# A change to a kernel

A Trainium2 kernel in raw Bass. Each change is traced through the code before it is run; then its result is given, and at the end why.

## The inputs

From the reference program:

~~~python
D_MODEL = 1024
BATCH = 1
SEQ = 256
DEPTH = 2
CHUNK = 64
EPS = 1e-6
NEG_INF = -1e30
HEAD_DIM = 64
N_Q_HEADS = 8
N_KV_HEADS = 2
Q_WIDTH = N_Q_HEADS * HEAD_DIM
KV_WIDTH = N_KV_HEADS * HEAD_DIM
WINDOW = 128
WINDOW_CHUNKS = WINDOW // CHUNK
ROPE_THETA = 500000.0
ROT_DIM = HEAD_DIM // 4
LRU_WIDTH = D_MODEL // 2
LRU_BLOCKS = 8
LRU_BLOCK = LRU_WIDTH // LRU_BLOCKS
CONV_WIDTH = 4
LRU_C = 8.0
IN_SPLITS = (Q_WIDTH, Q_WIDTH + KV_WIDTH, Q_WIDTH + 2 * KV_WIDTH, Q_WIDTH + 2 * KV_WIDTH + LRU_WIDTH)
IN_WIDTH = Q_WIDTH + 2 * KV_WIDTH + 2 * LRU_WIDTH
MIX_WIDTH = Q_WIDTH + LRU_WIDTH
SSM_GROUP = 16
SSM_GROUPS = D_MODEL // SSM_GROUP
SSM_STATE = 64
DT_MIN = 0.001
DT_MAX = 0.1
N_GROUPS = 4
EXPERTS_PER_GROUP = 4
N_EXPERTS = N_GROUPS * EXPERTS_PER_GROUP
TOP_K = 2
D_FF_EXPERT = 512
N_AB = (DEPTH + 1) // 2
N_C = DEPTH // 2
kernel_name = "hybrid_swa_rglru_s5_hmoe_block"
~~~

The reference program's inputs, by name, type and shape:

~~~text
x: float32 [1, 256, 1024]
c: float32 [1, 1024]
positions: int32 [1, 256]
ada_w: float32 [2, 1024, 6144]
ada_b: float32 [2, 6144]
norm_mix_g: float32 [2, 1024]
norm_ffn_g: float32 [2, 1024]
ab_w_in: float32 [1, 1024, 1792]
ab_sinks: float32 [1, 8]
ab_conv_w: float32 [1, 4, 512]
ab_conv_b: float32 [1, 512]
ab_gate_a_w: float32 [1, 8, 64, 64]
ab_gate_a_b: float32 [1, 512]
ab_gate_x_w: float32 [1, 8, 64, 64]
ab_gate_x_b: float32 [1, 512]
ab_lambda: float32 [1, 512]
ab_w_out: float32 [1, 1024, 1024]
s5_a_re: float32 [1, 64, 64]
s5_a_im: float32 [1, 64, 64]
s5_log_dt: float32 [1, 64]
s5_b_re: float32 [1, 64, 64, 16]
s5_b_im: float32 [1, 64, 64, 16]
s5_c_re: float32 [1, 64, 16, 64]
s5_c_im: float32 [1, 64, 16, 64]
s5_d: float32 [1, 64, 16]
s5_glu_w: float32 [1, 1024, 2048]
s5_glu_b: float32 [1, 2048]
moe_wg: float32 [2, 1024, 4]
moe_bg: float32 [2, 4]
moe_we: float32 [2, 1024, 4, 4]
moe_be: float32 [2, 4, 4]
moe_w1: float32 [2, 16, 1024, 512]
moe_w3: float32 [2, 16, 1024, 512]
moe_w2: float32 [2, 16, 512, 1024]
final_g: float32 [1024]
~~~

## The kernel

This version passes the check below. Parts that the changes do not touch are left out, as marked.

~~~python
from contextlib import ExitStack
import concourse.bass as bass
from concourse import mybir
F32 = mybir.dt.float32
I32 = mybir.dt.int32
ALU = mybir.AluOpType
ACT = mybir.ActivationFunctionType
AX = mybir.AxisListType
P = 128
D = 1024
T = 256
NB = T // P
KD = D // P
HALF = 512
CHUNK = 64
HEAD = 64
NQ, NKV = 8, 2
ROT = HEAD // 4
RH = ROT // 2
LRU = 512
LT = LRU // P
CONV = 4
IN_W = NQ * HEAD + 2 * NKV * HEAD + 2 * LRU
NG, EPG = 4, 4
NR = NG + NG * EPG
# ... lines 26 to 28 left out
SCALE = HEAD ** -0.5
ROPE_THETA = 500000.0
STATE, CH = 64, 16
NQT = 32
# ... lines 33 to 36 left out
SLOTS = 6
SLOT = 4096
ASLOTS = 2
ASLOT = 2048
N_WIN, N_WOUT, N_GLU = 4, 2, 4
PER_GROUP = 3 * EPG
N_MOE = NG * PER_GROUP
ADA_BASE = N_WIN + N_WOUT + N_MOE
GLU_BASE = ADA_BASE + 2
MOE_BASE = (N_WIN + N_WOUT, GLU_BASE + N_GLU)
ORDER = [("w1", 0), ("w3", 0), ("w1", 1), ("w3", 1), ("w2", 0), ("w1", 2), ("w3", 2), ("w2", 1),
# ... lines 48 to 54 stand in the diff
SH_M, SC_M, G_M, SH_F, SC_F, G_F = range(6)
PRIMED = dict.fromkeys(('he_ready', 'y_dve', 'heT_ready', 'y_act', 'sil_ready'), 1)
ROWS = {}
_at = 0
for _name, _n in (("mix0", KD), ("ffn0", KD), ("mix1", KD), ("ffn1", KD), ("s5d", KD),
                  ("conv_w", CONV * LT), ("conv_b", LT), ("ga_b", LT), ("gx_b", LT), ("lam", LT)):
    ROWS[_name] = (_at, _n)
    _at += _n
# ... lines 63 to 76 left out
def build(nc, a, out):
    ctx = ExitStack()
    with ctx:
        def sb(name, shape, dt=F32):
            return ctx.enter_context(nc.sbuf_tensor(name, shape, dt))
        sems = {}
        def S(name):
            if name not in sems:
                sems[name] = ctx.enter_context(nc.semaphore(name))
            return sems[name]
        ring = sb("ring", [P, SLOTS, SLOT])
        x = sb("x", [P, NB, D])
        xhat = sb("xhat", [P, NB, D])
        hT = sb("hT", [P, KD, T])
        yg = sb("yg", [P, NG, D])
# ... lines 92 to 94 left out
        before = sb("before", [P, P])
# ... lines 96 to 110 left out
        s5c = sb("s5c", [P, 9, NQT])
        work = sb("work", [P, WORK])
        PS = ctx.enter_context(nc.psum_tensor("PS", [P, 8, HALF], F32))
        bank = [PS[:, i, :] for i in range(8)]
# ... lines 115 to 127 left out
        rows = yg[0:N_ROWS, 0, 0:P]
        crow = yg[0:KD, 0, P:2 * P]
        brow = yg[0:6 * KD, 1, 0:2 * P].rearrange("r (l p) -> r l p", l=2)
        o = W0
        qkv = w3(o, NB, 768); o += NB * 768
        qT = w3(o, 4, T); o += 4 * T
        kT = w3(o, NKV, T); o += NKV * T
        xr = w3(o, LT, T); o += LT * T
        xc = w3(o, LT, T); o += LT * T
        gate = w3(o, LT, T); o += LT * T
        gaw = w3(o, 2, LT, P); o += 2 * LT * P
        rope = w3(o, 8, NB * RH); o += 8 * NB * RH
        rq = w3(o, 4, 10 * RH); o += 4 * 10 * RH
        smx = w3(o, 5, NB * NQ); o += 5 * NB * NQ
        sink = w3(o, NQ); o += NQ
# ... lines 143 to 156 stand in the diff
        he = w3(o, 2, HALF); o += 2 * HALF
        heT = w3(o, HALF); o += HALF
        gfrow = w3(o, D); o += D
        Et = w3(o, 2, NQT * 8)
        ca_t = w3(o, 2, HALF)
        stage = w3(o, HALF); o += HALF
        rtmp = w3(o, HALF); o += HALF
        assert o <= T0, o
        MTMP = 0
        hg_lo = hT[:, :, :].rearrange("p k t -> p (k t)").rearrange("p (k n) -> p k n", n=HALF)
        hg_hi = yg[:, 2:4, :].rearrange("p a (k n) -> p (a k) n", n=HALF)
# ... lines 168 to 195 left out
        E2 = w3(o, 2, NQT, 16)
        E1 = w3(o + 2 * NQT * 16, 2, NQT, 8)
        Ew = w3(o + 3 * NQT * 16, 5, NQT)
        Bl = w3(o, 2, NQT, CH)
        s5i = w3(o + 2 * NQT * CH, 3, P); o += 2 * KD * P
        assert o == WORK
        s5r = yg[:, 2:4, :].rearrange("p a (r n) -> p (a r) n", n=P)
# ... lines 203 to 218 left out
        TABLES = ((2, 0, 0, 6), (2, 0, 1, 7), (2, 1, 0, 4), (2, 1, 1, 5),
# ... lines 220 to 224 left out
        BATCHES = ((0, ADA_FIRST), (ADA_FIRST, ADA_EARLY), (ADA_EARLY, ADA_ALL))
# ... lines 226 to 229 left out
        def col(name, k):
            at, n = ROWS[name]
# ... lines 232 to 239 left out
        def loaded(eng, n, i=None):
# ... lines 241 to 243 left out
            eng.wait_ge(S(f"loaded{n % SLOTS}"), v if i is None else v + i * (16 * PER_GROUP // SLOTS))
        def u3(n, c=HALF):
            return ring[:, n % SLOTS, :].rearrange("p (k c) -> p k c", c=c)
# ... lines 247 to 256 left out
        def _(sp_):
            reader = {0: ("q_ps", 2), 1: ("xr_ps", 1), 2: ("gate_ps", 1), 3: ("gate_ps", 2), 4: ("m_ps", 3),
                      5: ("m_ps", 4)}
            reader.update({ADA_BASE + j: ("ada_used", ADA_ALL - 1 + j) for j in range(2)})
            reader.update({GLU_BASE + j: ("glu_ps", 4 * (j // 2) + 3 + j % 2) for j in range(N_GLU)})
            signal = {"w1": "a_ps", "w3": "b_ps", "w2": "y_ps"}
            def free_slot(n):
                m = n - SLOTS
                if m < 0:
                    return
                if m in reader:
                    sp_.wait_ge(S(reader[m][0]), reader[m][1])
                else:
                    L = int(m >= MOE_BASE[1])
                    w, e = ORDER[(m - MOE_BASE[L]) % PER_GROUP]
                    sp_.wait_ge(S(signal[w]), 16 * L + EPG * ((m - MOE_BASE[L]) // PER_GROUP) + e + 1)
            def send(n, src, c, width):
                free_slot(n)
                sp_.dma_start(u3(n, c)[:, :, 0:width], src).then_inc(S(f"loaded{n % SLOTS}"), 16)
            def send_expert(L, j, group):
                w, e = ORDER[j]
                sp_.dma_start(u3(MOE_BASE[L] + j, D if w == "w2" else FF), moe_src(L, w, group * EPG + e)).then_inc(
                    S(f"loaded{(MOE_BASE[L] + j) % SLOTS}"), 16)
            def send_ada(u):
                earlier = [m for m in range(u) if ADA_SLOT[m] == ADA_SLOT[u]]
                if earlier:
                    sp_.wait_ge(S("ada_used"), earlier[-1] + 1)
                c0 = u % A_UNITS * HALF
                sp_.dma_start(ada_unit(u), ada_v[u // A_UNITS, :, :, c0:c0 + HALF]).then_inc(
                    S(f"ada_slot_{ADA_SLOT[u]}"), 16)
            win = a["ab_w_in"][0].rearrange("(k p) n -> p k n", p=P)
            for u in range(ADA_FIRST):
                send_ada(u)
            for j in range(N_WIN):
                w = min(HALF, IN_W - j * HALF)
                if j == 3:
# ... lines 293 to 318 stand in the diff
                        for j in range(SLOTS):
                            w, e = ORDER[j + (0 if half == 0 else SLOTS)]
                            sp_.wait_ge(S(signal[w]), 16 * L + e + 1 + i * EPG)
                            send_expert(L, j + (SLOTS if half == 0 else 0), i + half)
                for j in range(SLOTS, PER_GROUP):
                    free_slot(n0 + (NG - 1) * PER_GROUP + j)
                    send_expert(L, j, NG - 1)
                sp_.wait_ge(S("over_known"), L + 1)
                n_over = sp_.value_load(rti[0:1, 0:1], min_val=0, max_val=T)
                grp = sp_.value_load(rti[0:1, 1:2], min_val=0, max_val=MAXG)
                with sp_.If(n_over > 0):
                    with sp_.Fori(0, EPG // 2) as ee:
                        for j in range(SLOTS):
                            w = ("w1", "w3", "w2")[j % 3]
                            sp_.wait_ge(S(f"over_used{L}"), ee * SLOTS + (j + 1))
                            cw = D if w == "w2" else FF
                            sp_.dma_start(u3(j, cw), moe_src(L, w, grp * EPG + ee * 2 + j // 3)).then_inc(
                                S(f"over_in{L}_{j}"), 16)
                    sp_.wait_ge(S(f"over_used{L}"), SLOTS + 3 * EPG)
                if L == 0:
                    glu = a["s5_glu_w"][0].rearrange("(k p) n -> p k n", p=P)
                    sp_.wait_ge(S("y_ps"), 16)
                    sp_.wait_ge(S("rot_out"), 32 * KD)
                    for h in range(2):
                        sp_.dma_start(rot[:, 4 * h:4 * h + 4], rot_d[:, 4 * h:4 * h + 4]).then_inc(S(f"rot_in{h}"), 16)
                    for u in range(ADA_EARLY, ADA_ALL):
                        send_ada(u)
                        if u == ADA_EARLY + 1:
                            for jj, q in enumerate((0, 2)):
                                send(GLU_BASE + jj, glu[:, :, q * HALF:(q + 1) * HALF], HALF, HALF)
                    for jj, q in ((2, 1), (3, 3)):
                        sp_.wait_ge(S("q_ready"), KD // 2 if jj == 2 else KD)
                        send(GLU_BASE + jj, glu[:, :, q * HALF:(q + 1) * HALF], HALF, HALF)
            for b in range(NB):
                sp_.wait_ge(S("out_ready"), b + 1)
                sp_.dma_start(out[0, b * P:(b + 1) * P, :], xhat[:, b, :]).then_inc(S("out_stored"), 16)
            sp_.wait_ge(S("out_stored"), 16 * NB)
        @block.gpsimd
        def _(pool):
# ... lines 358 to 374 left out
            s5_rows = a["s5_a_re"][0].rearrange("(q g) p -> q (g p)", g=2)
            pool.dma_start(s5i[0:NQT, 0, :], s5_rows).then_inc(S("s5_in"), 16)
            pool.dma_start(s5i[0:NQT, 1, :], a["s5_a_im"][0].rearrange("(q g) p -> q (g p)", g=2)).then_inc(
                S("s5_in"), 16)
            pool.dma_start(s5i[0:NQT, 2, 0:2], a["s5_log_dt"][0].rearrange("(q g) -> q g", g=2)).then_inc(
                S("s5_in"), 16)
            ch.link(g.memset(gaw[:, :, :, :], 0.0))
            for v, name in enumerate(("ab_gate_a_w", "ab_gate_x_w")):
                src = a[name][0].rearrange("(k b) d e -> b d k e", b=2)
                for b in range(2):
                    pool.dma_start(gaw[b * 64:(b + 1) * 64, v, :, b * 64:(b + 1) * 64], src[b]).then_inc(
                        S("gaw_in"), 16)
            pool.wait_ge(S("ada_used"), ADA_FIRST)
# ... lines 388 to 396 left out
            pool.wait_ge(S("xr_ps"), 2)
# ... lines 398 to 400 left out
            pool.wait_ge(S("lru_ready"), 1)
            pool.wait_ge(S("pv_done"), 6)
# ... lines 403 to 407 left out
            pool.wait_ge(S("s5c_ready"), 1)
            pool.wait_ge(S("ada_used"), ADA_EARLY)
# ... lines 410 to 494 left out
        def _(act):
# ... lines 496 to 505 left out
            for name, (at, n) in ROWS.items():
                dst = rows[at:at + n, :]
# ... lines 508 to 513 left out
                act.dma_start(dst, src).then_inc(S("rows_in"), 16)
# ... lines 515 to 519 left out
            s.activation(condz[:, :, 32], condc[:, :], ACT.Copy).then_inc(S("cond_ready"), 1)
            def norm(n):
# ... lines 522 to 525 left out
                s.activation(xhat[:, 0, :], x[:, 0, :], ACT.Square, accum_out=stat[:, 0:1]).then_inc(S("ss_act"), 1)
                act.wait_ge(S("var_ready"), n + 1)
                s.activation(stat[:, 4:6], stat[:, 2:4], ACT.Sqrt).then_inc(S("std_ready"), 1)
            def modulate(n):
                L, sec = n // 2, (SH_M if n % 2 == 0 else SH_F)
                act.wait_ge(S("modA_ready"), n + 1)
                for k in (0, 1, 4, 5):
                    act.wait_ge(S("xT_ps"), 4 * n + k // 2 + 1)
                    s.activation(hT[:, k, :], bank[k // 2][:, (k % 2) * T:(k % 2 + 1) * T], ACT.Identity, scale=modA[:, n, k:k + 1],
                                 bias=mod[:, L, sec, k:k + 1]).then_inc(S("hT_act"), 1)
            def gate_row(n):
                act.wait_ge(S("grow_ps"), n + 1)
                at, row = (4, grow) if n % 2 == 0 else (2, gfrow)
                s.activation(row[:, 0:HALF], bank[at], ACT.Copy)
                s.activation(row[:, HALF:], bank[at + 1], ACT.Copy).then_inc(S("grow_ready"), 1)
            norm(0)
            act.wait_ge(S("c_ps"), 2)
            ch.link(s.activation(cols[:, :], bank[4][:, 0:N_ROWS], ACT.Copy))
            s.activation(adab[:, :, :], bank[5][:, 0:12 * KD].rearrange("p (l n) -> p l n", l=2), ACT.Copy).then_inc(
                S("cols_ready"), 1)
            def rows_out(i):
                act.wait_ge(S("ada_used"), BATCHES[i][1])
                s.activation(arows[i], bank[7], ACT.Copy).then_inc(S("ada_rows"), 1)
            rows_out(0)
            R = s5r
            act.wait_ge(S("s5_in"), 16 * 3)
            s.activation(R[0:NQT, 2, 0:2], s5i[0:NQT, 2, 0:2], ACT.Exp).then_inc(S("s5_act"), 1)
            modulate(0)
            act.wait_ge(S("rope_arg"), 1)
            ch.link(s.activation(sp[:, 1, :], sp[:, 0, :], ACT.Exp))
            ch.link(s.activation(sp[:, 1, :], sp[:, 1, :], ACT.Ln, bias=1.0))
            s.activation(sp[:, 1, :], sp[:, 1, :], ACT.Copy).then_inc(S("sp_ln"), 1)
            act.wait_ge(S("rope_arg"), 2)
            s.activation(rope[:, 4:6, :], rope[:, 2:4, :], ACT.Sin).then_inc(S("rope_ready"), 1)
            act.wait_ge(S("s5_th"), 1)
            s.activation(R[0:NQT, 8:10, :], R[0:NQT, 10:12, :], ACT.Sin)
            s.activation(R[0:NQT, 7, :], R[0:NQT, 5, :], ACT.Exp).then_inc(S("s5_act"), 1)
# ... lines 563 to 579 stand in the diff
                    s.activation(P0[64:P, :, 0:P], P0[64:P, :, 0:P], ACT.Exp, scale=SCALE)
                else:
                    s.activation(P1[0:64, :, 64:192], P1[0:64, :, 64:192], ACT.Exp, scale=SCALE)
# ... lines 583 to 606 stand in the diff
                s.activation(lr_t[:, j, :], lr_r[:, j, :], ACT.Tanh, scale=sp[:, 2, j:j + 1])
            for j in range(LT):
                last = s.activation(lr_u[:, j, :], lr_r[:, j, :], ACT.Exp, scale=sp[:, 3, j:j + 1])
# ... lines 610 to 621 stand in the diff
                    act.wait_ge(S("tab_ps"), n_ + 1)
                    src, w, hf, at = TABLES[n_]
                    blk = bank[at]
                    if n_ < 4:
                        act.wait_ge(S("h1_zero"), 1)
                        for u in range(2):
                            pr_ = slice(u * 64, u * 64 + 64)
                            dst = H1[pr_, w, hf * 4:hf * 4 + 4, :].rearrange("p k (q g c) -> p (k q) g c", g=2, c=CH)[:, :, u, :]
                            src = blk[pr_, :].rearrange("p (k g c) -> p k g c", g=2, c=CH)[:, :, u, :]
                            last = s.activation(dst, src, ACT.Copy, scale=-1.0 if w else 1.0)
                    else:
                        last = s.activation((G0, G1)[src][:, w, hf * 4:hf * 4 + 4, :], blk.rearrange("p (k n) -> p k n", n=P),
                                            ACT.Copy)
                    last.then_inc(S("tab_evac"), 1)
            def ffn(L):
# ... lines 637 to 646 left out
                gate_row(n)
# ... lines 648 to 653 left out
                with act.Fori(0, NG) as i:
# ... lines 655 to 658 left out
                    def he_t(e):
                        act.wait_ge(S("heT_ps"), e0 + e + 1)
                        s.activation(heT[:, :], bank[2], ACT.Copy).then_inc(S("heT_ready"), 1)
                    def y_out(e):
                        act.wait_ge(S("y_ps"), e0 + e + 1)
                        s.activation(yg[:, e % 2, 0:HALF], bank[2], ACT.Copy).then_inc(S("y_act"), 1)
# ... lines 665 to 669 left out
                    s.activation(pt(0), bank[2], ACT.Copy).then_inc(S("pt_act"), 1)
# ... lines 671 to 683 left out
                with act.If(n_over > 0):
# ... lines 685 to 689 left out
                    s.activation(pt(0), bank[2], ACT.Copy).then_inc(did, 1)
                    for e in range(EPG):
                        act.wait_ge(S(f"over_used{L}"), SLOTS + 3 * e + 1)
                        s.activation(he[:, 0, :], bank[0], ACT.Silu).then_inc(did, 1)
                        act.wait_ge(pe_did, KD + 1 + e + 1)
                        s.activation(heT[:, :], bank[2], ACT.Copy).then_inc(did, 1)
                        act.wait_ge(S(f"over_used{L}"), SLOTS + 3 * e + 3)
                        s.activation(yg[:, 0, 0:HALF], bank[2], ACT.Copy).then_inc(did, 1)
            ffn(0)
            def k0_evac(half):
                act.wait_ge(S("k0_ps"), half + 1)
                for q4 in range(4):
                    pp = slice(32 * q4, 32 * q4 + 32)
# ... lines 703 to 714 left out
            def diagonal(k):
                if k >= 2:
                    act.wait_ge(S("y5_ps"), k - 1)
                s.activation(diagD[:, k % 2, :], ident[:, :], ACT.Copy, scale=col("s5d", k)).then_inc(
# ... lines 719 to 722 left out
            for k in range(KD):
                act.wait_ge(S("y5_ps"), k + 1)
                s.activation(actT[:, k, :].rearrange("p (j l) -> p l j", l=2),
                             bank[4 + k % 2][:, 0:T].rearrange("p (l j) -> p l j", l=2),
                             ACT.Gelu_apprx_tanh).then_inc(S("act_ready"), 1)
# ... lines 728 to 731 left out
            for m, (h, b) in enumerate(GLU_PAIRS):
                act.wait_ge(S("glu_ps"), 2 * m + 2)
                s.activation(q_a[:, m, :], bank[GLU_BANK[m][1]], ACT.Sigmoid).then_inc(S("glu_sig"), 1)
# ... lines 735 to 742 left out
        def _(dve):
# ... lines 744 to 777 left out
            def mod_evac(i):
                lo, hi = BATCHES[i]
# ... lines 780 to 787 left out
            def mod_scale(n):
                L, sec = n // 2, (SC_M if n % 2 == 0 else SC_F)
                at = ROWS[("mix0", "ffn0", "mix1", "ffn1")[n]][0]
# ... lines 791 to 802 left out
            at, n = ROWS["lam"]
# ... lines 804 to 856 left out
            tt(6, row(0), row(1), ALU.add).then_inc(S("s5_rows"), 1)
            dve.wait_ge(S("kv_ps"), 1)
            link(v.tensor_copy(qkv[:, :, HALF:768], bank[6].rearrange("p (b n) -> p b n", b=NB)))
            dve.wait_ge(S("q_evac"), 2)
            dve.wait_ge(S("rope_ready"), 1)
            for b in range(NB):
                hd = qkv[:, b, 0:640].rearrange("p (h n) -> p h n", n=HEAD)
# ... lines 864 to 867 left out
                v.tensor_tensor(t[0], x1, cc, ALU.mult)
                v.tensor_tensor(t[1], x2, ss, ALU.mult)
                v.tensor_tensor(t[2], x2, cc, ALU.mult)
                link(v.tensor_tensor(t[3], x1, ss, ALU.mult))
                v.tensor_tensor(x1, t[0], t[1], ALU.subtract)
                link(v.tensor_tensor(x2, t[2], t[3], ALU.add))
                kh = qkv[:, b, NQ * HEAD:640].rearrange("p (g n) -> p g n", g=NKV)
                v.tensor_copy(k2[:, b, :].rearrange("p (g u n) -> p g u n", g=NKV, u=2),
                              kh.unsqueeze(2).to_broadcast([P, NKV, 2, HEAD])).then_inc(S("rope_done"), 1)
                dve.wait_ge(S("rope_done"), b + 1)
            dve.wait_ge(S("s5_cols_ps"), 1)
            v.tensor_copy(s5c[:, :, :], bank[6][:, 0:9 * NQT].rearrange("p (r q) -> p r q", r=9)).then_inc(
                S("s5c_ready"), 1)
            dve.wait_ge(S("kv_ps"), 2)
            v.tensor_copy(kT[:, :, :], bank[6].rearrange("p (g t) -> p g t", g=NKV)).then_inc(S("kT_ready"), 1)
            dve.wait_ge(S("small_in"), 16 * 9)
# ... lines 884 to 903 stand in the diff
                        last = v.tensor_reduce(smx[lo:hi, 0, b * NQ + 4 * r:b * NQ + 4 * r + 4], sc[r][lo:hi, :, k0:k1],
                                               AX.X, ALU.max)
                link(last)
                link(v.tensor_tensor(mx, mx, sk, ALU.max))
                v.tensor_tensor(smx[:, 1, b * NQ:(b + 1) * NQ], sk, mx, ALU.subtract)
                for lo, hi, k0, k1 in rng:
                    for r in range(2):
                        m = smx[lo:hi, 0, b * NQ + 4 * r:b * NQ + 4 * r + 4].unsqueeze(2).to_broadcast(
                            [64, 4, k1 - k0])
# ... lines 913 to 919 stand in the diff
            for s_ in range(1, CONV):
                for j in range(LT):
                    last = v.scalar_tensor_tensor(xc[:, j, s_:], xr[:, j, 0:T - s_], col("conv_w", (3 - s_) * LT + j),
                                                  xc[:, j, s_:], ALU.mult, ALU.add)
                    if s_ < CONV - 1:
                        if j == LT - 1:
                            link(last)
            last.then_inc(S("xc_ready"), 1)
            for b in range(NB):
                pp = P0 if b == 0 else P1
                n_k = P * (b + 1)
                dve.wait_ge(S("p_exp"), b + 1)
                den = smx[:, 3, b * NQ:(b + 1) * NQ]
                link(v.tensor_reduce(den, pp[:, :, 0:n_k], AX.X, ALU.add))
                link(v.tensor_tensor(den, den, smx[:, 2, b * NQ:(b + 1) * NQ], ALU.add))
                link(v.reciprocal(den, den))
                v.tensor_tensor(pp[:, :, 0:n_k], pp[:, :, 0:n_k], den.unsqueeze(2).to_broadcast([P, NQ, n_k]),
                                ALU.mult).then_inc(S("p_ready"), 1)
            dve.wait_ge(S("lru_a"), 1)
            link(v.tensor_tensor(lr_i, lr_i, xc[:, :, :], ALU.mult))
            link(v.tensor_tensor(lr_r, lr_u, lr_u, ALU.mult))
            v.scalar_tensor_tensor(lr_t.rearrange("p k t -> p (k t)"), lr_r.rearrange("p k t -> p (k t)"), 1.0,
                                   lr_t.rearrange("p k t -> p (k t)"), ALU.add, ALU.mult).then_inc(S("lru_b2"), 1)
            dve.wait_ge(S("lru_a"), 2)
            link(v.tensor_tensor(lr_i, lr_i, lr_t, ALU.mult))
            for j in range(LT):
                last = v.tensor_tensor_scan(lr_r[:, j, :], lr_u[:, j, :], lr_i[:, j, :], 0.0, ALU.mult, ALU.add)
            link(last)
            v.tensor_tensor(mixT[:, 4:8, :], lr_r, gate[:, :, :], ALU.mult).then_inc(S("lru_ready"), 1)
# ... lines 949 to 951 left out
            def residual(n, waits, psum):
                dve.wait_ge(S("grow_ready"), n + 1)
                tmp = xhat[:, 0, :].rearrange("p (h n) -> p h n", h=2)
# ... lines 955 to 964 left out
            def ffn(L):
# ... lines 966 to 1042 left out
                with dve.Fori(0, NG) as i:
# ... lines 1044 to 1049 left out
                    def y_out(e):
                        dve.wait_ge(S("y_ps"), e0 + e + 1)
                        v.tensor_copy(yg[:, e % 2, HALF:], bank[3]).then_inc(S("y_dve"), 1)
# ... lines 1053 to 1073 left out
                with dve.If(n_over > 0):
# ... lines 1075 to 1081 left out
                    for e in range(EPG):
                        dve.wait_ge(S(f"over_act{L}"), 5 + 3 * e + 1)
                        dve.wait_ge(S(f"over_used{L}"), SLOTS + 3 * e + 2)
                        v.tensor_tensor(he[:, 0, :], he[:, 0, :], bank[1], ALU.mult).then_inc(did, 1)
                        dve.wait_ge(S(f"over_used{L}"), SLOTS + 3 * e + 3)
                        v.tensor_copy(yg[:, 0, HALF:], bank[3]).then_inc(did, 1)
# ... lines 1088 to 1143 left out
            for b in range(NB):
                v.tensor_tensor(xhat[:, b, :], xhat[:, b, :], fing, ALU.mult).then_inc(S("out_ready"), 1)
        @block.tensor
        def _(pe):
            mm = nc.tensor.matmul
            PE_ONLY = bass.OrderedEngineSet([pe.engine])
            def tr(dst, src, n=P):
                return nc.tensor.transpose(dst, src, ident[0:n, 0:n])
# ... lines 1152 to 1155 left out
            tr(bank[2][:, 0:KD], crow, KD).then_inc(S("c_ps"), 1)
# ... lines 1157 to 1160 left out
            def ada(lo, hi):
                for u in range(lo, hi):
                    pe.wait_ge(S(f"ada_slot_{ADA_SLOT[u]}"), ada_turn(u))
                    if u == ADA_FIRST:
                        pe.wait_ge(S("ada_rows"), 1)
                    if u == ADA_EARLY:
                        pe.wait_ge(S("tab_evac"), 11)
                    r = u % ADA_EARLY
                    first, final = [u == b[0] for b in BATCHES], [u == b[1] - 1 for b in BATCHES]
                    for k in range(KD):
                        j = k % 4
                        last = mm(bank[7][32 * j:32 * j + 32, :], condz[:, k, 32 - r:64 - r], ada_unit(u)[:, k, :],
                                  start=any(first) and k < 4, stop=any(final) and k >= 4)
                    last.then_inc(S("ada_used"), 1)
            def ada_cols(i):
                pe.wait_ge(S("ada_rows"), i + 1)
                lo, hi = BATCHES[i]
                n, r = hi - lo, lo % ADA_EARLY
                for c4 in range(4):
                    last = mm(bank[6 if i == 0 else 7][:, c4 * n:(c4 + 1) * n], arows[i][:, c4 * P:(c4 + 1) * P],
                              sel[:, r:r + n], start=True, stop=True)
                last.then_inc(S("ada_cols_ps"), 1)
            def turn_x(n):
                for b in range(NB):
                    pe.wait_ge(S("xhat_ready"), 2 * n + b + 1)
                    for c in range(4):
                        for kk in range(2):
                            last = tr(bank[c][:, kk * T + b * P:kk * T + (b + 1) * P],
                                      xhat[:, b, (2 * c + kk) * P:(2 * c + kk + 1) * P])
# ... lines 1190 to 1194 left out
            def gate_row(n):
                L, sec = n // 2, (G_M if n % 2 == 0 else G_F)
                pe.wait_ge(S("mod_cols"), (2, 2, 3, 3)[n])
                at = 4 if n % 2 == 0 else 2
                for k in range(KD):
                    last = mm(bank[at + k // 4][:, (k % 4) * P:(k % 4 + 1) * P], bcol(mod[:, L, sec, k:k + 1]),
                              ident[:, :], start=True, stop=True)
                last.then_inc(S("grow_ps"), 1)
            ada(0, 2)
            turn_x(0)
            ada(2, ADA_FIRST)
            pe.wait_ge(S("rows_in"), 16 * (len(ROWS) + 2))
            tr(bank[4][:, 0:N_ROWS], rows, N_ROWS)
            tr(bank[5][:, 0:6 * KD], brow[:, 0, :], 6 * KD)
            tr(bank[5][:, 6 * KD:12 * KD], brow[:, 1, :], 6 * KD).then_inc(S("c_ps"), 1)
            ada_cols(0)
            hT_ready(0)
            loaded(pe, 0)
            for b in range(NB):
                for k in range(KD):
                    last = mm(bank[4 + b], hT[:, k, b * P:(b + 1) * P], u3(0)[:, k, :], start=k == 0, stop=k == KD - 1)
                last.then_inc(S("q_ps"), 1)
            loaded(pe, 1)
            for b in range(NB):
                for k in range(KD):
# ... lines 1220 to 1254 stand in the diff
                    last = tr(bank[4 + t // 2][:, (t % 2) * T + b * P:(t % 2) * T + (b + 1) * P],
# ... lines 1256 to 1290 stand in the diff
                for m, (hh, kb) in enumerate(part):
                    last = tr(bank[6 if f % 2 == 0 else 0][:, m * P:(m + 1) * P], pp[:, hh, kb * P:(kb + 1) * P])
                last.then_inc(S("pT_ps"), 1)
# ... lines 1294 to 1333 stand in the diff
                    if n_ == 0:
                        pe.wait_ge(S("cn_in"), 64)
                    if n_ == 2:
                        pe.wait_ge(S("grow_ready"), 1)
                    if n_ == 7:
                        pe.wait_ge(S("tab_evac"), 5)
                    if n_ == 11:
                        pe.wait_ge(S("tab_evac"), 9)
                    for kk in range(4):
                        last = tr(bank[at][:, kk * P:(kk + 1) * P], (G0, G1, Cn)[src][:, w, hf * 4 + kk, :])
# ... lines 1344 to 1346 left out
            def product_up(dst, e, w, narrow, block_in=None):
                for k in range(KD):
                    if block_in is not None:
                        block_in(k)
                    if narrow:
                        for u in range(2):
                            last = mm(dst[64 * u:64 * u + 64, 0:256], hg[k][:, e * P:e * P + 64],
                                      w[:, k, 256 * u:256 * u + 256], start=k == 0, stop=k == KD - 1)
                    else:
                        last = mm(dst, hg[k][:, e * P:(e + 1) * P], w[:, k, :], start=k == 0, stop=k == KD - 1)
                return last
            def turn_he(src, narrow):
                for c4 in range(2 if narrow else 4):
                    last = tr(bank[2][:, c4 * P:(c4 + 1) * P], src[:, c4 * P:(c4 + 1) * P])
                return last
            def product_down(w, narrow):
# ... lines 1363 to 1365 left out
                for h, c4 in steps:
                    at = (c4 % 2) * P + (c4 // 2) * 64 if narrow else c4 * P
                    dst = bank[2 + h][64 * h:64 * h + 64, :] if narrow else bank[2 + h]
                    last = mm(dst, heT[:, at:at + (64 if narrow else P)], w[:, c4, h * HALF:(h + 1) * HALF],
                              start=c4 == 0, stop=c4 == KF - 1)
                return last
            def gather_block(k, narrow):
                n_s = 64 if narrow else P
                for b in range(NB):
                    last = mm(bank[k % 2].rearrange("p (e n) -> p e n", n=P)[:, :, 0:n_s], xhat[:, b, k * P:(k + 1) * P],
# ... lines 1376 to 1382 left out
            def scatter(e, at, narrow):
                for b in range(NB):
                    for h in range(2):
                        pp = slice(64 * h, 64 * h + 64) if narrow else slice(0, P)
# ... lines 1387 to 1389 left out
            def ffn(L):
# ... lines 1391 to 1396 left out
                for k in range(KD):
                    pe.wait_ge(S(("hT_act", "hT_dve")[k // 2 % 2]), 4 * n + k // 4 * 2 + k % 2 + 1)
                    j = k % 4
                    at = (L * KD + k) * NR
# ... lines 1401 to 1423 left out
                with pe.Fori(0, NG) as i:
# ... lines 1425 to 1439 left out
                    def up(e, narrow):
# ... lines 1441 to 1445 left out
                        for w, sem, last_reader, bk in (("w1", "a_ps", "sil_ready", 0), ("w3", "b_ps", "he_ready", 1)):
# ... lines 1447 to 1450 left out
                            product_up(bank[bk], e, u3(n0 + j), narrow, hg_in if e == 0 and bk == 0 else None).then_inc(S(sem), 1)
# ... lines 1452 to 1455 left out
                    def down(e, narrow):
# ... lines 1457 to 1469 left out
                        product_down(u3(n0 + j, D), narrow).then_inc(S("y_ps"), 1)
# ... lines 1471 to 1493 left out
                def overflow():
# ... lines 1495 to 1504 left out
                    for e in range(EPG):
                        for j in range(2):
                            q = (e % 2) * 3 + j
                            pe.wait_ge(S(f"over_in{L}_{q}"), 16 * (e // 2 + 1))
                            product_up(bank[j], e, u3(q), False).then_inc(S(f"over_used{L}"), 1)
# ... lines 1510 to 1514 left out
                        product_down(u3(q, D), False).then_inc(S(f"over_used{L}"), 1)
# ... lines 1516 to 1552 left out
            def states(k):
# ... lines 1554 to 1557 left out
                for w in range(2):
                    for l, tab in enumerate((G0, G1)):
                        for q4 in range(4):
                            pp = slice(32 * q4, 32 * q4 + 32)
# ... lines 1562 to 1564 left out
            def outputs(k):
                m = k % 2
                dst = bank[4 + m]
# ... lines 1568 to 1647 left out
~~~

## The check

Each version is built for the chip and then run in the instruction-level simulator with its race detector on. The run must end, and the outputs must be finite and agree with the reference within bounds. A version can fail by a data race, a semaphore race, a deadlock, NaN or inf, wrong values, a read of memory that it has not written, or a refusal by the build. The simulator fills memory that was never written with NaN and refuses most reads of bytes that still belong to an earlier tile.

## Change 1, to the kernel above

~~~diff
--- before.py
+++ after.py
@@ -48,7 +48,7 @@
          ("w1", 3), ("w3", 3), ("w2", 2), ("w2", 3)]
 AT = {key: n for n, key in enumerate(ORDER)}
 A_UNITS = 12
-ADA_SLOT = (4, 5, 3, "a", 4, 5, "a", 4, 5, "a", 4, 5, "a", 0, 1, 2) + (0, 1) * 4
+ADA_SLOT = (4, 5, 3, "a", 4, 5, "a", 0, 1, "a", 2, 3, "a", 0, 1, 2) + (0, 1) * 4
 ADA_FIRST = 4
 ADA_EARLY = 16
 ADA_ALL = 24
@@ -143,14 +143,12 @@
         sp = w3(o, 4, LT); o += 4 * LT
         assert o <= WORK - 2 * KD * P, o
         mixT = yg[:, 0:2, :].rearrange("p a (k t) -> p (a k) t", t=T)
-        lr_r = yg[:, 2, :].rearrange("p (k t) -> p k t", t=T)
-        lr_i = yg[:, 3, :].rearrange("p (k t) -> p k t", t=T)
-        P0 = hT[:, 0:4, :].rearrange("p k t -> p (k t)").rearrange("p (h n) -> p h n", n=P)
-        PT = hT[:, 4:8, :].rearrange("p k t -> p (k t)").rearrange("p (s n) -> p s n", n=HALF)
+        lr_r, lr_i = hT[:, 0:LT, :], hT[:, LT:2 * LT, :]
+        P0 = yg[:, 2, :].rearrange("p (h n) -> p h n", n=P)
+        PT = yg[:, 3, :].rearrange("p (s n) -> p s n", n=HALF)
         P1 = xhat[:, :, :].rearrange("p b n -> p (b n)").rearrange("p (h n) -> p h n", n=T)
         k2 = xhat[:, 0, 0:HALF].rearrange("p (b n) -> p b n", b=NB)
-        lr_t = xhat[:, 0, :].rearrange("p (k t) -> p k t", t=T)
-        lr_u = xhat[:, 1, :].rearrange("p (k t) -> p k t", t=T)
+        lr_t, lr_u = xr, qT
         o = 0
         pick = w3(o, NB, EPG, P); o += NB * EPG * P
         pickW = w3(o, NB, EPG, P); o += NB * EPG * P
@@ -293,26 +291,22 @@
                     send_ada(4)
                     sp_.wait_ge(S("ada_used"), 3)
                 send(j, win[:, :, j * HALF:j * HALF + w], HALF, w)
-            for u in range(5, A_UNITS):
-                send_ada(u)
             wout = a["ab_w_out"][0].rearrange("(k p) n -> p k n", p=P)
-            for j in range(N_WOUT):
-                sp_.wait_ge(S("ada_used"), A_UNITS - N_WOUT + j + 1)
-                send(N_WIN + j, wout[:, :, j * HALF:(j + 1) * HALF], HALF, HALF)
-            for u in range(A_UNITS, ADA_EARLY):
-                if u == 13:
-                    sp_.wait_ge(S("q_ps"), 2)
-                if u == 14:
-                    sp_.wait_ge(S("xr_ps"), 1)
-                if u == 15:
-                    sp_.wait_ge(S("gate_ps"), 1)
+            slot_free = {7: ("q_ps", 2), 8: ("xr_ps", 1), 10: ("gate_ps", 1), 11: ("gate_ps", 2)}
+            for u in range(5, ADA_EARLY):
+                if u == 9:
+                    for j in range(N_WOUT):
+                        sp_.wait_ge(S("ada_used"), 5 + j)
+                        send(N_WIN + j, wout[:, :, j * HALF:(j + 1) * HALF], HALF, HALF)
+                if u in slot_free:
+                    sp_.wait_ge(S(slot_free[u][0]), slot_free[u][1])
                 send_ada(u)
             for L in range(2):
                 n0 = MOE_BASE[L]
-                for j in range(SLOTS):
+                for j in ((3, 0, 1, 2, 4, 5), range(SLOTS))[L]:
                     free_slot(n0 + j)
-                    if L == 0 and j < 3:
-                        sp_.wait_ge(S("ada_used"), 14 + j)
+                    if L == 0 and j < 4:
+                        sp_.wait_ge(S("ada_used"), (14, 15, 16, 12)[j])
                     send_expert(L, j, 0)
                 with sp_.Fori(0, NG - 1) as i:
                     for half in range(2):
@@ -563,17 +557,12 @@
             for b in range(NB):
                 act.wait_ge(S("q_ps"), b + 1)
                 s.activation(qkv[:, b, 0:HALF], bank[4 + b], ACT.Copy).then_inc(S("q_evac"), 1)
-            act.wait_ge(S("xr_ps"), 1)
-            s.activation(xr[:, 0:2, :], bank[0].rearrange("p (j t) -> p j t", j=2), ACT.Copy)
-            act.wait_ge(S("xr_ps"), 2)
-            s.activation(xr[:, 2:4, :], bank[1].rearrange("p (j t) -> p j t", j=2), ACT.Copy).then_inc(S("xr_ready"), 1)
-            act.wait_ge(S("gate_ps"), 2)
-            s.activation(gate[:, :, :], PS[:, 2:4, :].rearrange("p b (j t) -> p (b j) t", j=2),
-                         ACT.Gelu_apprx_tanh).then_inc(S("gate_ready"), 1)
             act.wait_ge(S("q_ps"), 3)
             s.activation(qT[:, :, :], PS[:, 4:6, :].rearrange("p b (j t) -> p (b j) t", j=2), ACT.Copy).then_inc(
                 S("qT_ready"), 1)
-            for b in range(NB):
+            act.wait_ge(S("xr_ps"), 1)
+            s.activation(xr[:, 0:2, :], bank[0].rearrange("p (j t) -> p j t", j=2), ACT.Copy).then_inc(S("xr_ready"), 1)
+            def exp_scores(b):
                 act.wait_ge(S("s_less_m"), b + 1)
                 if b == 0:
                     s.activation(P0[0:64, :, 0:64], P0[0:64, :, 0:64], ACT.Exp, scale=SCALE)
@@ -583,24 +572,35 @@
                     s.activation(P1[64:P, :, P:T], P1[64:P, :, P:T], ACT.Exp, scale=SCALE)
                 s.activation(smx[:, 2, b * NQ:(b + 1) * NQ], smx[:, 1, b * NQ:(b + 1) * NQ], ACT.Exp,
                              scale=SCALE).then_inc(S("p_exp"), 1)
-            for f in range(6):
+            exp_scores(0)
+            act.wait_ge(S("xr_ps"), 2)
+            s.activation(xr[:, 2:4, :], bank[1].rearrange("p (j t) -> p j t", j=2), ACT.Copy).then_inc(S("xr_ready"), 1)
+            exp_scores(1)
+            act.wait_ge(S("gate_ps"), 2)
+            s.activation(gate[:, :, :], PS[:, 0:2, :].rearrange("p b (j t) -> p (b j) t", j=2),
+                         ACT.Gelu_apprx_tanh).then_inc(S("gate_ready"), 1)
+            def pT_evac(f):
                 act.wait_ge(S("pT_ps"), f + 1)
                 if f >= 2:
                     act.wait_ge(S("pv_done"), f - 1)
                 s.activation(PT[:, f % 2, :], bank[6 if f % 2 == 0 else 0], ACT.Copy).then_inc(S("pT_ready"), 1)
-            act.wait_ge(S("pv_done"), 2)
-            s.activation(mixT[:, 0:4, 0:P], bank[1].rearrange("p (i t) -> p i t", i=4), ACT.Copy)
-            act.wait_ge(S("pv_done"), 6)
-            s.activation(mixT[:, 0:4, P:T], bank[4].rearrange("p (i t) -> p i t", i=4), ACT.Copy).then_inc(
-                S("attn_ready"), 1)
+            pT_evac(0)
+            pT_evac(1)
             act.wait_ge(S("lru_ps"), 1)
             for j in range(LT):
                 s.activation(lr_r[:, j, :], PS[:, 2 + j // 2, (j % 2) * T:(j % 2 + 1) * T], ACT.Sigmoid,
                              bias=col("ga_b", j))
             for j in range(LT):
-                last = s.activation(lr_i[:, j, :], PS[:, 5 + j // 2, (j % 2) * T:(j % 2 + 1) * T], ACT.Sigmoid,
+                last = s.activation(lr_i[:, j, :], PS[:, 4 + j // 2, (j % 2) * T:(j % 2 + 1) * T], ACT.Sigmoid,
                                     bias=col("gx_b", j))
             last.then_inc(S("lru_ri"), 1)
+            for f in range(2, 6):
+                pT_evac(f)
+            act.wait_ge(S("pv_done"), 2)
+            s.activation(mixT[:, 0:4, 0:P], bank[1].rearrange("p (i t) -> p i t", i=4), ACT.Copy)
+            act.wait_ge(S("pv_done"), 6)
+            s.activation(mixT[:, 0:4, P:T], bank[2].rearrange("p (i t) -> p i t", i=4), ACT.Copy).then_inc(
+                S("attn_ready"), 1)
             act.wait_ge(S("lru_ri"), 1)
             act.wait_ge(S("sp_ready"), 1)
             for j in range(LT):
@@ -610,12 +610,11 @@
             last.then_inc(S("lru_a"), 1)
             act.wait_ge(S("lru_b2"), 1)
             s.activation(lr_t[:, :, :], lr_t[:, :, :], ACT.Sqrt).then_inc(S("lru_a"), 1)
-            rows_out(1)
-            act.wait_ge(S("lru_ready"), 1)
             for v, name in enumerate(("s5_c_re", "s5_c_im")):
                 for u in range(2):
                     s.dma_start(Cn[:, v, :, u * 64:(u + 1) * 64],
                                 a[name][0].rearrange("(k g) c p -> (g c) k p", k=KD)).then_inc(S("cn_in"), 16)
+            rows_out(1)
             gate_row(0)
             def table_evac(lo, hi):
                 for n_ in range(lo, hi):
@@ -884,20 +883,18 @@
             sk = smx[:, 4, 0:NQ]
             link(v.tensor_scalar(sk.rearrange("p (r i) -> p r i", r=2), sink[:, :].rearrange("p (i r) -> p r i", r=2),
                                  1.0 / SCALE, None, ALU.mult))
+            for pp, lo, hi, k0, k1 in ((P0, 0, 64, 64, P), (P1, 0, 64, 0, 64), (P1, 0, 64, 192, T), (P1, 64, P, 0, P)):
+                v.memset(pp[lo:hi, :, k0:k1], 0.0)
             for b in range(NB):
                 pp = P0 if b == 0 else P1
                 n_k = P * (b + 1)
                 dve.wait_ge(S("s_ps"), b + 1)
                 if b == 0:
-                    sc = [PS[:, r, :].rearrange("p (i n) -> p i n", n=P) for r in range(2)]
+                    sc = [PS[:, 4 + r, :].rearrange("p (i n) -> p i n", n=P) for r in range(2)]
                     rng = [(0, 64, 0, 64), (64, P, 0, P)]
-                    zero = [(0, 64, 64, P)]
                 else:
                     sc = [PS[:, w:w + 2, :].rearrange("p b (i n) -> p (b i) n", n=T) for w in (4, 2)]
                     rng = [(0, 64, 64, 192), (64, P, P, T)]
-                    zero = [(0, 64, 0, 64), (0, 64, 192, T), (64, P, 0, P)]
-                for lo, hi, k0, k1 in zero:
-                    v.memset(pp[lo:hi, :, k0:k1], 0.0)
                 mx = smx[:, 0, b * NQ:(b + 1) * NQ]
                 for lo, hi, k0, k1 in rng:
                     for r in range(2):
@@ -913,7 +910,7 @@
                         last = v.tensor_tensor(pp[lo:hi, 4 * r:4 * r + 4, k0:k1], sc[r][lo:hi, :, k0:k1], m,
                                                ALU.subtract)
                 last.then_inc(S("s_less_m"), 1)
-            dve.wait_ge(S("xr_ready"), 1)
+            dve.wait_ge(S("xr_ready"), 2)
             for j in range(LT):
                 link(v.tensor_scalar(xc[:, j, :], xr[:, j, :], col("conv_w", 3 * LT + j), col("conv_b", j),
                                      ALU.mult, ALU.add))
@@ -1220,35 +1217,44 @@
                     last = mm(bank[6][:, b * 256:(b + 1) * 256], hT[:, k, b * P:(b + 1) * P], u3(1)[:, k, 0:256],
                               start=k == 0, stop=k == KD - 1)
             last.then_inc(S("kv_ps"), 1)
-            ada(4, 6)
-            def feature_tile(dst, w):
+            ada(4, 5)
+            pe.wait_ge(S("s5_rows"), 1)
+            for m, r in enumerate((4, 8, 9, 10, 11, 5, 6, 12, 13)):
+                last = tr(bank[3][:, m * NQT:(m + 1) * NQT], s5r[0:NQT, r, :], NQT)
+            last.then_inc(S("s5_cols_ps"), 1)
+            def feature_tile(dst, at):
+                w = u3(at // HALF)[:, :, at % HALF:at % HALF + P]
                 for k in range(KD):
                     last = mm(dst, w[:, k, :], hT[:, k, :], start=k == 0, stop=k == KD - 1)
                 return last
-            for j in range(LT):
-                at = 768 + j * P
+            half_bank = lambda j: bank[j // 2][:, (j % 2) * T:(j % 2 + 1) * T]
+            def xr_tile(j):
                 if j == 2:
                     loaded(pe, 2)
-                w = u3(at // HALF)[:, :, at % HALF:at % HALF + P]
-                last = feature_tile(bank[j // 2][:, (j % 2) * T:(j % 2 + 1) * T], w)
+                last = feature_tile(half_bank(j), 768 + j * P)
                 if j % 2:
                     last.then_inc(S("xr_ps"), 1)
-                    ada(6 + j // 2, 7 + j // 2)
-            for j in range(LT):
-                at = 1280 + j * P
+            def gate_tile(j):
+                if j % 2 == 0:
+                    pe.wait_ge(S("xr_ready"), j // 2 + 1)
                 if j == 2:
                     loaded(pe, 3)
-                w = u3(at // HALF)[:, :, at % HALF:at % HALF + P]
-                last = feature_tile(bank[2 + j // 2][:, (j % 2) * T:(j % 2 + 1) * T], w)
+                last = feature_tile(half_bank(j), 1280 + j * P)
                 if j % 2:
                     last.then_inc(S("gate_ps"), 1)
-                    ada(8 + j // 2, 9 + j // 2)
-                if j == 1:
-                    pe.wait_ge(S("s5_rows"), 1)
-                    pe.wait_ge(S("rope_done"), 1)
-                    for m, r in enumerate((4, 8, 9, 10, 11, 5, 6, 12, 13)):
-                        last = tr(bank[6][:, m * NQT:(m + 1) * NQT], s5r[0:NQT, r, :], NQT)
-                    last.then_inc(S("s5_cols_ps"), 1)
+            def scores(b):
+                n_k = P * (b + 1)
+                for i in range(4):
+                    for r in range(2):
+                        h = 2 * i + r
+                        if b == 0:
+                            dst = PS[:, 4 + r, i * P:(i + 1) * P]
+                        else:
+                            dst = PS[:, (4, 2)[r] + i // 2, (i % 2) * T:(i % 2 + 1) * T]
+                        pp = slice(64 * r, 64 * r + 64)
+                        last = mm(dst, qT[pp, i, b * P:(b + 1) * P], kT[pp, h // 4, 0:n_k], start=True, stop=True)
+                last.then_inc(S("s_ps"), 1)
+            xr_tile(0)
             for b in range(NB):
                 pe.wait_ge(S("rope_done"), b + 1)
                 for t in range(4):
@@ -1256,35 +1262,41 @@
                               qkv[:, b, t * P:(t + 1) * P])
                 if b == NB - 1:
                     last.then_inc(S("q_ps"), 1)
-                pe.wait_ge(S("s5c_ready"), 1)
                 for g in range(NKV):
                     last = tr(bank[6][:, g * T + b * P:g * T + (b + 1) * P], k2[:, b, g * P:(g + 1) * P])
                 if b == NB - 1:
                     last.then_inc(S("kv_ps"), 1)
+            xr_tile(1)
             pe.wait_ge(S("qT_ready"), 1)
             pe.wait_ge(S("kT_ready"), 1)
-            pe.wait_ge(S("xr_ready"), 1)
-            pe.wait_ge(S("gate_ready"), 1)
-            for b in range(NB):
-                n_k = P * (b + 1)
-                for i in range(4):
-                    for r in range(2):
-                        h = 2 * i + r
-                        if b == 0:
-                            dst = PS[:, r, i * P:(i + 1) * P]
-                        else:
-                            dst = PS[:, (4, 2)[r] + i // 2, (i % 2) * T:(i % 2 + 1) * T]
-                        pp = slice(64 * r, 64 * r + 64)
-                        last = mm(dst, qT[pp, i, b * P:(b + 1) * P], kT[pp, h // 4, 0:n_k], start=True, stop=True)
-                last.then_inc(S("s_ps"), 1)
-            ada(10, 12)
+            scores(0)
+            xr_tile(2)
+            xr_tile(3)
+            pe.wait_ge(S("s_less_m"), 1)
+            pe.wait_ge(S("s5c_ready"), 1)
+            scores(1)
+            ada(5, 6)
+            gate_tile(0)
+            gate_tile(1)
+            ada(6, 7)
+            gate_tile(2)
+            gate_tile(3)
+            pe.wait_ge(S("xc_ready"), 1)
+            pe.wait_ge(S("gaw_in"), 64)
+            pe.wait_ge(S("s_less_m"), 2)
+            for v_ in range(2):
+                for j in range(LT):
+                    last = mm(PS[:, (2, 4)[v_] + j // 2, (j % 2) * T:(j % 2 + 1) * T], gaw[:, v_, j, :], xc[:, j, :],
+                              start=True, stop=True)
+            last.then_inc(S("lru_ps"), 1)
             f = 0
             pieces = [(0, [(hh, 0) for hh in range(0, 4)]), (0, [(hh, 0) for hh in range(4, 8)])]
             pieces += [(1, [(hh, kb) for hh in (2 * m, 2 * m + 1) for kb in range(2)]) for m in range(4)]
             def turn_p(f):
                 b, part = pieces[f]
                 pe.wait_ge(S("p_ready"), b + 1)
-                pe.wait_ge(S("s_less_m"), b + 1)
+                if f == 1:
+                    pe.wait_ge(S("gate_ready"), 1)
                 if f >= 2:
                     pe.wait_ge(S("pT_ready"), f - 1)
                 pp = P0 if b == 0 else P1
@@ -1294,40 +1306,41 @@
             def weigh(f):
                 b, part = pieces[f]
                 pe.wait_ge(S("pT_ready"), f + 1)
+                if b == 1:
+                    pe.wait_ge(S("lru_ri"), 1)
                 for m, (hh, kb) in enumerate(part):
                     r, i = hh // 4, hh % 4
                     h = 2 * i + r
                     at = (NQ + NKV) * HEAD + (h // 4) * HEAD
-                    last = mm(bank[(1, 4)[b]][64 * r:64 * r + 64, i * P:(i + 1) * P], qkv[:, kb, at:at + HEAD],
+                    last = mm(bank[(1, 2)[b]][64 * r:64 * r + 64, i * P:(i + 1) * P], qkv[:, kb, at:at + HEAD],
                               PT[:, f % 2, m * P:(m + 1) * P], start=kb == 0, stop=kb == b)
                 last.then_inc(S("pv_done"), 1)
             turn_p(0)
             for f in range(6):
                 if f < 5:
                     turn_p(f + 1)
+                    ada(7 + f, 8 + f)
                 weigh(f)
-            pe.wait_ge(S("xc_ready"), 1)
-            pe.wait_ge(S("gaw_in"), 64)
-            for v_ in range(2):
-                for j in range(LT):
-                    last = mm(PS[:, (2, 5)[v_] + j // 2, (j % 2) * T:(j % 2 + 1) * T], gaw[:, v_, j, :], xc[:, j, :],
-                              start=True, stop=True)
-            last.then_inc(S("lru_ps"), 1)
-            ada(A_UNITS, ADA_EARLY)
-            ada_cols(1)
-            pe.wait_ge(S("lru_ri"), 1)
-            pe.wait_ge(S("attn_ready"), 1)
-            pe.wait_ge(S("lru_ready"), 1)
             for h in range(2):
                 loaded(pe, N_WIN + h)
-            for b in range(NB):
-                for h in range(2):
-                    for k in range(KD):
-                        last = mm(bank[2 * b + h], mixT[:, k, b * P:(b + 1) * P], u3(N_WIN + h)[:, k, :],
-                                  start=k == 0, stop=k == KD - 1)
+            pe.wait_ge(S("attn_ready"), 1)
+            def mix_out(b, h, lo, hi):
+                for k in range(lo, hi):
+                    last = mm(bank[2 * b + h], mixT[:, k, b * P:(b + 1) * P], u3(N_WIN + h)[:, k, :],
+                              start=k == 0, stop=k == KD - 1)
+                if hi == KD:
                     last.then_inc(S("m_ps"), 1)
-                    if (b, h) == (0, 0):
-                        gate_row(0)
+            tiles = [(b, h) for b in range(NB) for h in range(2)]
+            for b, h in tiles:
+                mix_out(b, h, 0, LT)
+            ada(A_UNITS, ADA_EARLY)
+            pe.wait_ge(S("lru_ready"), 1)
+            for b, h in tiles:
+                mix_out(b, h, LT, KD)
+                if (b, h) == (0, 1):
+                    ada_cols(1)
+                if (b, h) == (1, 0):
+                    gate_row(0)
             def turn_tables(lo, hi):
                 for n_ in range(lo, hi):
                     src, w, hf, at = TABLES[n_]
~~~

### Trace

1. Hunks in diff order.
- `ADA_SLOT`: units 7, 8, 10, 11 move to ring slots 0, 1, 2, 3.
- Views: `lr_r, lr_i` to `hT`; `P0` and `PT` to `yg[:, 2]` and `yg[:, 3]`; `lr_t` to `xr`; `lr_u` to `qT`.
- SP: one loop over units 5 to 15 with `slot_free`; `wout` is sent before unit 9; experts in order 3, 0, 1, 2, 4, 5.
- ACT, first part: qT evacuated first, `xr_ready` now counts to 2, scores exponentials split, gate read from banks 0 and 1.
- ACT, second part: `pT_evac`, gate sigmoids from banks 2 to 5, attention b=1 from bank 2. Third part: the `lru_ready` wait before the `Cn` DMAs is removed.
- DVE: memsets hoisted, b=0 scores read from banks 4 and 5, `xr_ready` waited at 2.
- PE, first part: s5 transposes go earlier, into `bank[3]`; xr, gate and score tiles interleaved; the LRU matmuls move ahead of the P transposes.
- PE, second part: `gate_ready` and `lru_ri` waits, ada units 7 to 11 among the pieces, output product split into halves `0..LT` and `LT..KD`.

2. Do the new ada slots overwrite live weights? Slot 0 (win 0) is read until `q_ps` 2, and unit 7 waits on that. Slot 1 holds kv columns and xr tiles 0 and 1 (768 to 1023), so `xr_ps` 1 suffices for unit 8. Slot 2 holds columns 1024 to 1535, that is xr tiles 2 and 3 and gate tiles 0 and 1: `gate_ps` 1. Slot 3: `gate_ps` 2, and `send_ada` also waits for unit 2. Closed.

3. Can SP and PE wait on each other? SP sends 4, 5, 6 (`ada_used` 4 for slot "a"), 7, 8, then `wout` at `ada_used` 5 and 6. PE runs `ada(4, 5)`, and `ada(5, 6)` after `scores(1)`; unit 5 was sent before any of this blocks. Unit 9 needs `ada_used` 7, from `ada(6, 7)` after `gate_tile(1)`. Win 3 was sent before unit 5, so `gate_tile(2)` is served. Units 10 and 11 need gate_ps 1 and 2, both before the piece loop that consumes 7 to 11. Unit 12 needs used 10; 13, 14 and 15 need 8, 9 and 11. Closed. Experts: j=3 waits for 12, slots 0, 1, 2 for 14, 15, 16, which are units 11, 13, 14, 15 plus one. Closed by `(14, 15, 16, 12)[j]`.

4. The s5 columns. PE now does `tr(bank[3][:, m * NQT:(m + 1) * NQT], s5r[0:NQT, r, :], NQT)` for m = 0 to 8, then increments `s5_cols_ps`. Who reads bank 3? The consumer on DVE is `dve.wait_ge(S("s5_cols_ps"), 1)` followed by `v.tensor_copy(s5c[:, :, :], bank[6][:, 0:9 * NQT]...)`. Is that line in a hunk? The DVE hunks begin at `sk = smx[:, 4, 0:NQ]`, later in the code, and no hunk covers the copy. It still reads bank 6, columns 0 to 287.

5. What is in bank 6 then, and is its next writer ordered with that read? It holds the kv product, whose columns 0 to 255 are b=0 and 256 to 511 are b=1. The next PE write is `tr(bank[6][:, g * T + b * P:...], k2[...])`: b=0 writes columns 0 to 127 and 256 to 383; b=1 writes 128 to 255 and 384 to 511. Before it the old code had `pe.wait_ge(S("s5c_ready"), 1)`; the diff deletes it there and places it before `scores(1)`. What remains is `rope_done` b+1. DVE increments `rope_done` before it issues the s5c copy: after b=1 it reaches 2, and the copy follows. So once `rope_done` is 1, PE may write bank 6 columns 0 to 127 while DVE is still roping b=1; after 2, PE writes 128 to 255 while DVE runs the copy over 0 to 287. `s5_cols_ps` was incremented before all of these and orders nothing later. `qT_ready` comes after the transposes. No wait separates the copy from the transposes, in either direction.

6. Could another semaphore order them indirectly? DVE waits for `kv_ps` 2 only after the copy, and PE waits for `s5c_ready` only after the transposes and `scores(0)`. Thus the overlap is unordered on the same bytes, bank and quadrants. The Trainium skill's PSUM page says that TensorE writing and VectorE reading the same bank and quadrant at once is a collision that hardware does not arbitrate. Even without the overlap, `s5c` would hold k or kv numbers instead of the S5 columns, so the second layer would also be wrong, but only much later.

7. Remaining banks. Gate tile 0 overwrites bank 0 after `xr_ready` 1, tile 2 overwrites bank 1 after 2. `scores(0)` uses banks 4 and 5 after `qT_ready`; `scores(1)` uses 4, 5, 2, 3 after `s_less_m` 1. LRU uses 2 to 5 after `s_less_m` 2. Piece 1 reaches bank 0 after `gate_ready`, and `weigh(0)` uses bank 1 after that same wait. `weigh(2)` uses bank 2 after `lru_ri`. Closed.

8. Remaining memory. P0 and PT cover `s5r`; its transposes are done, since DVE waited for `s5_cols_ps` before its memset. The P1 memset covers `k2`, whose transposes finished by `kv_ps` 2. `hT` is rewritten by `lr_r` after `lru_ps`, which follows all gate tiles. `xr` and `qT` are rewritten after the convolution (`xc_ready`) and the scores. Closed. The place of `Cn` is left out, so its earlier DMA cannot be judged.

9. Does PE or ACT block before the fault? PE needs `s5_rows`, which DVE gives before its first `kv_ps` wait; ACT's two printed `s5_act` increments come before `q_evac`. Later, ACT evacuates pieces 0 and 1 before waiting on `lru_ps`, already issued by PE, and gives `lru_ri` before pieces 2 to 5. `weigh(2)` can proceed. No cycle appears in the printed lines.

10. Weighing: the unordered bank 6 accesses of step 5 are present on every schedule and come early, in the first layer. The wrong `s5c` contents of step 4 are equally certain but would show only later. The forecast is that the race detector reports the DVE copy from bank 6 against the PE transposes of `k2`.

Verdict before the run: it fails with a data race (chance of passing: 3 in 100).

### Result

The version failed with a data race.

~~~text
PsumBankConflict: PSUM bank conflict (core 0): DVE READ(PS) and the earlier PE WRITE(PS) both use PSUM bank 6, partitions 0-31, and nothing orders them: the earlier instruction is PE instruction #119 and engine DVE is only synchronized with PE instructions through #105.
Prior Instruction I-2566 :  PE Matmult out=[dt.float32@PS_set+3328:[[4096, 128], [1, 128]]] in=[dt.float32@ident_set:[[128, 128], [1, 128]], dt.float32@xhat_set+128:[[2048, 128], [1, 128]]] start_tensor_calc=True stop_tensor_calc=True is_transpose=True tile_size=(128, 128) tile_position=(0, 0) 
Current Instruction I-1525 : DVE TensorCopy wait:S[s5_cols_ps]>=1 out=[dt.float32@s5c_set:[[288, 128], [1, 288]]] in=[dt.float32@PS_set+3072:[[4096, 128], [1, 288]]]  update:S[s5c_ready]++1
~~~

## Trying a fix

Steps 4 and 5 found this fault. `PS_set+3072` with 288 columns is the `s5c` copy, still on bank 6; `PS_set+3328` is the `k2` transpose for g=1, b=0, reading `xhat_set+128`. The copy must follow the S5 transposes to `bank[3]`.

~~~diff
--- before.py
+++ after.py
@@ -876,5 +876,5 @@
                 dve.wait_ge(S("rope_done"), b + 1)
             dve.wait_ge(S("s5_cols_ps"), 1)
-            v.tensor_copy(s5c[:, :, :], bank[6][:, 0:9 * NQT].rearrange("p (r q) -> p r q", r=9)).then_inc(
+            v.tensor_copy(s5c[:, :, :], bank[3][:, 0:9 * NQT].rearrange("p (r q) -> p r q", r=9)).then_inc(
                 S("s5c_ready"), 1)
             dve.wait_ge(S("kv_ps"), 2)
~~~

The copy now reads what `s5_cols_ps` announces, and the next writer of bank 3, `scores(1)`, waits for `s5c_ready`. Bank 6 is rewritten by the `k2` transposes only after `rope_done`, which follows the kv copy. No count or space changes. The remaining risk is a fault hidden behind this one: the `Cn` DMAs lost their `lru_ready` wait and its place is left out, as are several Pool lines. A pass is likely. Chance of passing: 85 in 100.

The patched version passed the check.

The run confirms the one-line patch in the simulator; the patched version was not run on a chip. It cures the fault: the copy now reads the bank that `s5_cols_ps` announces, and no wait was added. It gives up no overlap and no part of the change. The pass also settles, there only, the forecast's doubt about the `Cn` DMAs. Taking the S5 transposes back to bank 6, with the `rope_done` and `s5c_ready` waits before and after them, would also mend it, but would take back that part of the change (not run).

## Why change 1 failed

The deciding rule, in the message and in the Trainium skill's PSUM page, is that two engines on one bank and quadrant must be ordered. Before the change, the S5 columns lay in the bank that the copy read, and the `s5c_ready` wait held the `k2` transposes back. A chip would be harmed in any case, since `s5c` takes its numbers from the wrong bank (not run).

The trace in hindsight. The forecast was right. Steps 4 and 5 decided it, and they hold: the unedited `bank[6]` copy and the moved `s5c_ready` wait. Step 5 singled out columns 0 to 127 and 128 to 255 as overlapping writes. The message names the other b=0 block, 256 to 383, which step 5 had listed.

The second fault named in steps 4 and 6, wrong `s5c` contents, is absent from the patched version. Its pass supports the closures of steps 2, 3, 7, 8 and 9 in the simulator. Step 8 had left open whether `Cn` could be loaded earlier.

To carry over. When a change moves a PSUM product to another bank, check that every consumer reads the new bank. When it also moves a wait that guarded a bank, check for each bank which semaphore orders the accesses that remain there with that bank's next writer.
